# A change to a kernel

A Trainium2 kernel in Tile. Each change is traced through the code before it is run; then its result is given, and at the end why.

## The inputs

From the reference program:

~~~python
D_MODEL = 1024
BATCH = 1
SEQ = 512
DEPTH = 2
DEC_BATCH = 8
DEC_SEQ = 4
PAST_LEN = 4096
PAGE_SIZE = 128
N_MIXERS = 2
N_CONV_LAYERS = (DEPTH + 1) // 2
N_RET_LAYERS = DEPTH // 2
CONV_WIDTH = 3
N_HEADS = 4
QK_DIM = D_MODEL
HEAD_DK = QK_DIM // N_HEADS
V_DIM = 2 * D_MODEL
HEAD_DV = V_DIM // N_HEADS
RET_IN = 2 * QK_DIM + 2 * V_DIM
CHUNK = 128
D_FF = -(-8 * D_MODEL // (3 * 256)) * 256
RMS_EPS = 1e-6
GN_EPS = 1e-6
ROPE_BASE = 10000.0
kernel_name = "hybrid_shortconv_retention_decode_step"
_drawn_inputs = setup_inputs
def setup_inputs(seed: int = 0) -> dict:
    key = jax.random.key(seed)
    ks = jax.random.split(key, 16)
    nrm = jax.random.normal
    D = D_MODEL
    return {
        "x_prompt": nrm(ks[0], (BATCH, SEQ, D), jnp.float32),
        "x_sample": nrm(ks[1], (DEC_BATCH, DEC_SEQ, D), jnp.float32),
        "state_conv": nrm(ks[2], (N_CONV_LAYERS, DEC_BATCH, CONV_WIDTH - 1, D), jnp.float32),
        "state_ret": 0.5 * nrm(ks[3], (N_RET_LAYERS, DEC_BATCH, N_HEADS, HEAD_DK, HEAD_DV), jnp.float32),
        "norm_mix": 1.0 + 0.02 * nrm(ks[4], (DEPTH, D), jnp.float32),
        "norm_ffn": 1.0 + 0.02 * nrm(ks[5], (DEPTH, D), jnp.float32),
        "conv_w_in": nrm(ks[6], (N_CONV_LAYERS, D, 3 * D), jnp.float32) * D ** -0.5,
        "conv_w": nrm(ks[7], (N_CONV_LAYERS, CONV_WIDTH, D), jnp.float32) * CONV_WIDTH ** -0.5,
        "conv_w_out": nrm(ks[8], (N_CONV_LAYERS, D, D), jnp.float32) * D ** -0.5,
        "ret_w_in": nrm(ks[9], (N_RET_LAYERS, D, RET_IN), jnp.float32) * D ** -0.5,
        "ret_gn": 1.0 + 0.02 * nrm(ks[10], (N_RET_LAYERS, V_DIM), jnp.float32),
        "ret_w_out": nrm(ks[11], (N_RET_LAYERS, V_DIM, D), jnp.float32) * V_DIM ** -0.5,
        "ffn_w_gate": nrm(ks[12], (DEPTH, D, D_FF), jnp.float32) * D ** -0.5,
        "ffn_w_up": nrm(ks[13], (DEPTH, D, D_FF), jnp.float32) * D ** -0.5,
        "ffn_w_down": nrm(ks[14], (DEPTH, D_FF, D), jnp.float32) * D_FF ** -0.5,
        "final_norm": 1.0 + 0.02 * nrm(ks[15], (D,), jnp.float32),
    }
def setup_inputs(seed=0):
    import zlib
    import numpy as np
    out = dict(_drawn_inputs(seed))
    spreads = {}
    factors = {'norm_ffn': 3.157, 'ret_gn': 7.439, 'final_norm': 2.848}
    for name, (base, spread) in spreads.items():
        noise = np.random.default_rng([zlib.crc32(name.encode()), seed]).standard_normal(out[name].shape)
        drawn = base * np.exp(spread * noise) if base else spread * noise
        out[name] = __import__('jax').numpy.asarray(drawn.astype(out[name].dtype))
    for name, factor in factors.items():
        out[name] = (out[name] * factor).astype(out[name].dtype)
    return out
~~~

## The kernel

This version passes the check below. Parts that the changes do not touch are left out, as marked.

~~~python
import itertools
from contextlib import ExitStack
import concourse.bass as bass
import concourse.tile as tile
from concourse import mybir
from concourse._compat import with_exitstack
F32 = mybir.dt.float32
F32R = mybir.dt.float32r
AF = mybir.ActivationFunctionType
ALU = mybir.AluOpType
P = 128
D = 1024
KT = D // P
SEQ = 512
NB = 8
DS = 4
NS = NB * DS
NSLOT = NB * (2 + DS)
T = SEQ + NS
TS = NSLOT + SEQ
HT = T // 2
NH = 4
DV = 512
FF = 2816
FJ = FF // P
HJ = FJ // 2
KP = KT // 2
# ... lines 28 to 37 left out
AHEAD = (1, 2)
QAHEAD = (2, 3)
# ... lines 40 to 43 left out
def hybrid_decode_kernel(ctx: ExitStack, tc: tile.TileContext, a: dict, o: dict):
    nc = tc.nc
    const = ctx.enter_context(tc.tile_pool(name="const", bufs=1))
    resid = ctx.enter_context(tc.tile_pool(name="resid", bufs=1))
    wts = ctx.enter_context(tc.tile_pool(name="wts", bufs=3))
    uid = [0]
    def nm(s):
        uid[0] += 1
        return f"{s}_{uid[0]}"
    ps = ctx.enter_context(tc.tile_pool(name="ps", bufs=2, space=bass.MemoryType.PSUM))
    kinds, at = ["m"], [0]
# ... lines 55 to 61 left out
        return ps.tile([P, 2, 512], F32, tag="mm", name=nm("mm"), bufs=2)
    def bank():
        return ps.tile([P, 512], F32, tag="sm", name=nm("sm"), bufs=4)
# ... lines 65 to 77 left out
    columns = [(mask_p, slice(0, 512)), (where_p, slice(800, 1312)), (mask_r, slice(1312, NCONST)), (rest, slice(512, 800))]
# ... lines 79 to 93 left out
        return vec[:, 72 + kt : 73 + kt]
    x = [resid.tile([P, T], F32, tag=f"x{k}", name=f"x{k}") for k in range(KT)]
# ... lines 96 to 103 stand in the diff
    fe = resid.tile([P, 4, NH], F32, tag="fe", name="fe")
    last_load, second_load = [None], [None]
    def parts2(n, pool=None, tags=("wh", "wl")):
        return [(pool or wts).tile([P, n], F32R, tag=t, name=nm(t)) for t in tags]
    def load_piece(src, n, parts=False, sw=None, keep=None, adding=False):
# ... lines 109 to 114 left out
        def load(c=slice(0, n), queue=nc.sync):
            last_load[0] = queue.dma_start(w[:, c], src[:, c])
        def parted(c=slice(0, n)):
            if adding:
                return (split_adding if adding is True else mixed)(wh, wl, w, src)
            return split(wh[:, c], wl[:, c], w[:, c])
        if keep is not None:
            keep.append(w)
# ... lines 123 to 132 left out
    def project(pt, wh, wl, off, ah, al, first=True, last=True, ks=None, hfs=(0, 1), weave=iter(())):
        ks = list(ks or range(len(ah)))
        for k in ks:
            c = slice(off + k * P, off + (k + 1) * P)
            for i, (w, act) in enumerate(((wh, ah), (wh, al), (wl, ah))):
# ... lines 138 to 145 left out
            next(weave, None)
# ... lines 147 to 150 left out
    def split(dh, dl, src):
        h = nc.scalar.activation(dh, src, AF.Copy)
        last_low[0] = nc.vector.tensor_sub(dl, src, dh.bitcast(F32))
        return h
# ... lines 155 to 210 left out
        for _ in range(rest):
# ... lines 212 to 219 left out
        for _ in range(n):
# ... lines 221 to 227 left out
        for _ in range(n):
# ... lines 229 to 231 left out
        for _ in steps:
# ... lines 233 to 254 left out
    def weights7(src1, src2, sw, n, adding=False, spare=None, first=1, fourth=False, whole=False, later=(), held=None, guard=()):
        order = (first, 1 - first)
        two = {i: wts.tile([P, 2 * n], F32, tag="w", name=nm("w")) for i in order[: 1 if fourth else 2]}
# ... lines 258 to 303 left out
    class Job:
# ... lines 305 to 308 left out
        weave = iter(())
# ... lines 310 to 364 left out
        def middle(self, nxt=None):
            if not self.order:
                self.parted(nxt)
                nxt = None
# ... lines 369 to 388 left out
    def run(jobs, order, after, steps, ahead=False, guard=False, between=None):
        last_third[0] = None
        jobs[0].order = order
        jobs[0].begin()
        jobs[0].weave = jobs[1].weave = steps
        for i, job in enumerate(jobs):
            nxt = jobs[i + 1] if i + 1 < len(jobs) else None
            if nxt is not None:
                if guard and last_third[0] is not None:
                    nxt.places["guard"] = [last_third[0]] + ([made7["low4"]] if i == 1 else [])
                nxt.prepare()
            if between and i == 0:
                between()
            apart = i == 0 and (ahead or not order)
            job.middle(nxt if apart else None)
            if nxt is not None and not (i == 0 and ahead):
                nxt.begin()
            job.end()
            after(i)
    last_add, last_third, last_copy = [None], [None], [None]
    def summed(dst, finish):
        def take(what, src):
            d = dst()
            first = {"u1": d[:, 0, :HT], "u2": d[:, 0, HT:], "p5": d[:, 1, HT:]}
            more = {"c11": first["u1"], "c12": first["u2"], "u3": first["p5"]}
# ... lines 414 to 422 left out
    with ExitStack() as c0:
        low = c0.enter_context(tc.tile_pool(name="cv0", bufs=1, reuse_waits="tile"))
        sw = c0.enter_context(tc.tile_pool(name="cvs", bufs=1, reuse_waits="tile"))
        tp = c0.enter_context(tc.tile_pool(name="cv", bufs=4, reuse_waits="tile"))
        one = c0.enter_context(tc.tile_pool(name="cv1", bufs=1, reuse_waits="tile"))
        high = c0.enter_context(tc.tile_pool(name="cv2", bufs=1, side="right", reuse_waits="tile"))
        R2 = halves(sqlast)
        st = mask_p[:, : KT * NB * 2].rearrange("p (k b s) -> p k b s", k=KT, b=NB)
# ... lines 431 to 475 left out
        def products(f, js, weave=iter(())):
            pts = []
            for j in js:
                wh, wl = load_piece(a["cvin"][3 * f + j], KT * P, sw=sw if 3 * f + j == 3 else None)
                pt = psum()
                project(pt, wh, wl, 0, xh, xl, weave=weave)
                pts.append(pt)
            return pts
# ... lines 484 to 501 left out
        def temp(tag, n=T):
            return tp.tile([P, 2 * TS], F32, tag="t", name=nm(tag))[:, : 2 * n].rearrange("p (a b) -> p a b", a=2)
# ... lines 504 to 533 left out
            yhh = low.tile([P, 2, T], F32R, tag=f"y{f // 2}", name=nm("yh"))
            (split if f == KT - 2 else split_adding)(yhh, yll[:, f : f + 2, :], b)
            yh.extend(yhh[:, i, :] for i in range(2))
        yh = []
        yll = high.tile([P, KT, T], F32R, tag="yl", name="yl")
        yl = [yll[:, k, :] for k in range(KT)]
# ... lines 540 to 594 left out
        turn = [0]
        pair[1] = c2
        jobs = [job(f, j) for f in range(2, KT, 2) for j in (1, 2, 0) if f > 2 or j != 1]
# ... lines 598 to 626 left out
    def ffn(layer, next_gain, then=None):
        with ExitStack() as c1:
            tp = c1.enter_context(tc.tile_pool(name=f"ff{layer}", bufs=4, reuse_waits="tile"))
            sw = c1.enter_context(tc.tile_pool(name=f"sw{layer}", bufs=1, reuse_waits="tile"))
            fp = c1.enter_context(tc.tile_pool(name=f"ffp{layer}", bufs=2, reuse_waits="tile"))
            one = c1.enter_context(tc.tile_pool(name=f"ffo{layer}", bufs=1, reuse_waits="tile"))
# ... lines 633 to 643 left out
            turned, waiting = {}, []
# ... lines 645 to 652 left out
            def tail(m, g, u):
# ... lines 654 to 669 left out
                waiting.append(sums)
# ... lines 671 to 704 left out
            def gate_up(m):
# ... lines 706 to 710 left out
                def gate(what, src):
# ... lines 712 to 753 left out
            def down(ms, order):
                ah, al = group_acts(ms)
                held = {m % KP for m in ms if m < HJ - 1}
                g = len(ms)
                older = [k for k in range(2 * g) if k % g < g - 1]
# ... lines 759 to 780 left out
            jobs, behind = [], {}
# ... lines 782 to 807 left out
            def after(i):
                if i in behind:
                    later[behind[i]]()
# ... lines 811 to 820 left out
    def final(ms, acts, group_weights, fp, tp):
# ... lines 822 to 824 left out
        def products(hf, weave=iter(())):
            c = slice(hf * HT, (hf + 1) * HT)
            for n in range(KT - LATE, KT):
                wh, wl = ws[n - KT + LATE]
                pt = [None, None]
                pt[hf] = bank()
                project(pt, wh, wl, 0, ah, al, hfs=(hf,), weave=weave if n == KT - LATE + 1 else iter(()))
                nc.vector.tensor_add(x[n][:, c], x[n][:, c], half(pt, hf)[:, :HT])
                square_sum(n, tp, "gu", 4, c=c, add=nc.vector, join=not hf)
                yield
# ... lines 835 to 841 left out
        def scale(hf):
# ... lines 843 to 856 left out
            with tc.issue_after(first_product[0].ins) if hf else ExitStack():
# ... lines 858 to 860 left out
            for i, at in enumerate((0, P, HT - P)):
# ... lines 862 to 870 left out
        def idle(n, ins):
            with tc.issue_after(ins):
                wm = bank()
                for _ in range(n):
                    last_spread[0] = nc.tensor.matmul(wm[:, :P], ones, ones, start=True, stop=True)
        drain(products(0))
        first = scale(0)
        second = products(1, itertools.islice(behind(first, 0), 3))
# ... lines 879 to 897 left out
    dram = ctx.enter_context(tc.tile_pool(name="dram", bufs=1, space=bass.MemoryType.DRAM))
    qk_made = [dram.tile([P, 2, T], F32, tag=f"qk{w}", name=nm("qkm")) for w in range(2)]
# ... lines 900 to 905 stand in the diff
        ws = [load_piece(a["rtqk"][0, 2 + dt], KT * P) for dt in range(2)]
        pts = [psum() for _ in ws]
        for part in (MADE[:KP], MADE[KP:]):
            for (wh, wl), pt in zip(ws, pts):
                first = part[0] == MADE[0]
                project(pt, wh, wl, 0, xh, xl, first, not first, ks=part, weave=iter(()) if first else steps)
        qs = []
        for dt in range(2):
            qw = load_piece(a["rtqk"][0, dt], KT * P, adding="half")
            qs.append(psum() if dt else [bank(), bank()])
            project(qs[dt], *qw, 0, xh, xl, weave=steps)
        drain(steps)
        made = [tp.tile([P, 2, T], F32, tag="gu", name=nm("qk")) for _ in range(2)]
        for which, two in ((1, pts), (0, qs)):
            for dt, pt in enumerate(two):
                each(lambda p, d: nc.scalar.activation(d, p, AF.Copy), pt, halves(made[which][:, dt, :]))
            nc.scalar.dma_start(qk_made[which], made[which])
        ft = tp.tile([P, 3, P], F32, tag="gu", name=nm("ft"))
# ... lines 924 to 927 left out
        def factors():
            pt = bank()
            nc.tensor.transpose(pt[:, : 4 * NH], ft[: 4 * NH, 0, :], ident[: 4 * NH, : 4 * NH])
            nc.tensor.transpose(pt[:, 4 * NH : 5 * NH], ft[:NH, 1, :], ident[:NH, :NH])
            tab = pt[:, : 4 * NH].rearrange("p (t h) -> p t h", h=NH)
            ri = ft[:, 2, :4]
            nc.gpsimd.tensor_tensor(ri, rN[:, :4], expo[:, 6:7].to_broadcast([P, 4]), op=ALU.pow)
            scale, back = [r.unsqueeze(2).to_broadcast([P, 4, NH]) for r in (rN[:, :4], ri)]
            nc.vector.tensor_mul(fv[:, :4, :], tab, scale)
            nc.vector.tensor_scalar(
                fv[:, 4, :], pt[:, 4 * NH : 5 * NH], rN[:, 5:6], rN[:, 5:6], op0=ALU.mult, op1=ALU.mult
            )
            nc.vector.tensor_mul(fe, tab, back)
            nc.vector.scalar_tensor_tensor(fe, fe, 256.0 * EPS, fe, op0=ALU.mult, op1=ALU.mult)
            nc.vector.tensor_mul(fv[:, :4, :], fv[:, :4, :], scale)
        sums = {}
        for i, k in enumerate(MADE[::2]):
            f = fp.tile([P, 4, HT], F32, tag="f", name=nm("f"))
            with ExitStack() as order:
# ... lines 947 to 957 left out
            split(*sums[k], f)
        def operand(k, which):
            if which in (1, 2, 3):
                kt, c = k + (KP if which > 1 else 0), slice(HT, T) if which == 3 else slice(0, HT)
                return xh[kt][:, c], xl[kt][:, c]
# ... lines 963 to 965 left out
        turn = [0]
        def spare():
            turn[0] += 1
            pool, tag = ((sw, "w4"), (wp, "snap"))[turn[0] % 2]
            return lambda: pool.tile([P, KP * P], F32, tag=tag, name=nm("w4"))
        pending = []
        def flush():
            while pending:
                with tc.issue_after(last_first[0].ins):
                    pending.pop(0)()
        def gates(h, n):
            made = {}
            def tile2():
                if not made:
                    made[0] = tp.tile([P, 2, T], F32, tag="gu", name=nm("gate"))
                return made[0]
            def gate(what, src):
                g = tile2()
                if what == "c11":
                    flush()
                elif what == "c21":
                    nc.scalar.activation(g[:, 1, :HT], src, AF.Copy)
                    def shaped():
                        r = R.rearrange("p a b -> p (a b)").unsqueeze(1).to_broadcast([P, 2, T])
                        nc.vector.tensor_mul(g, g, r)
                        nc.scalar.activation(g, g, AF.Silu)
                        for i in range(2):
                            nc.scalar.activation(g[:, i, :], g[:, i, :], AF.Copy, scale=g_ret(h * 4 + n + i))
                        nc.scalar.dma_start(gate_made[h][:, n : n + 2, :], g)
                    pending.append(shaped)
            def qk(what, src):
                g = tile2()
                if what == "c11":
# ... lines 999 to 1020 stand in the diff
        wide("m")
        vp = c2.enter_context(tc.tile_pool(name="rtv", bufs=1, reuse_waits="tile"))
        qp = c2.enter_context(tc.tile_pool(name="rtq", bufs=1, reuse_waits="tile"))
        kp = c2.enter_context(tc.tile_pool(name="rtk", bufs=1, reuse_waits="tile"))
        tp = c2.enter_context(tc.tile_pool(name="rt", bufs=2, reuse_waits="tile"))
        one = c2.enter_context(tc.tile_pool(name="rt1", bufs=1, reuse_waits="tile"))
        sp = c2.enter_context(tc.tile_pool(name="st", bufs=3, reuse_waits="tile"))
# ... lines 1028 to 1035 left out
        place = one.tile([P, 4], F32, tag="place", name="place")
        nc.vector.tensor_reduce(
            place, ident.rearrange("p (g q c) -> p q g c", g=4, q=4), axis=mybir.AxisListType.XY, op=ALU.add
# ... lines 1039 to 1041 left out
        def signs():
            both = one.tile([P, 1], F32, tag="both", name="both")
            nc.gpsimd.tensor_tensor(both, place[:, 0:1], place[:, 2:3], op=ALU.add)
            nc.gpsimd.tensor_tensor(sign[:, 0:1], both, place[:, 1:2], op=ALU.subtract)
            nc.gpsimd.tensor_tensor(both, place[:, 0:1], place[:, 1:2], op=ALU.add)
            nc.gpsimd.tensor_tensor(sign[:, 1:2], both, place[:, 2:3], op=ALU.subtract)
            nc.gpsimd.tensor_tensor(sign[:, 2:4], mask_r, sign[:, 1:2].to_broadcast([P, 2]), op=ALU.mult)
            nc.gpsimd.tensor_tensor(low_k, mask_r, place[:, 2:3].to_broadcast([P, 2]), op=ALU.mult)
        xs = one.tile([P, KT, NS], F32, tag="xs", name="xs")
        for kt in range(KT):
# ... lines 1052 to 1066 stand in the diff
                    nc.sync.dma_start(t, src)
            for t, c in (columns[0], columns[2]):
# ... lines 1069 to 1072 left out
            with tc.issue_after(last_mixed[0].ins):
                for hf in range(2):
                    c = slice(hf * HT, (hf + 1) * HT)
                    t = kp.tile([P, 2, HT], F32, tag="rt0", name=nm("rt0"), bufs=1)
                    rotate(st["rot"][1][:, :, c], t[:, 0, :], t[:, 1, :], c)
                rotate(st["rot"][0], *products())
                nc.vector.tensor_add(put, where_p[:, :P], where_p[:, P : 2 * P])
        v2_split = [None]
        def qk_project(h, st, which, dt, inside=None):
            wh, wl, load, parted = load_piece(a["rtqk"][h, which * 2 + dt], KT * P, parts=True)
            load()
            with tc.issue_after(v2_split[0].ins) if dt else ExitStack():
                parted()
            pt = [bank(), bank()] if inside else psum()
            if inside:
                project(pt, wh, wl, 0, xh, xl, last=False, ks=range(KP + 2))
                inside()
                project(pt, wh, wl, 0, xh, xl, first=False, ks=range(KP + 2, KT))
            else:
                project(pt, wh, wl, 0, xh, xl)
            r = st["rot"][which]
            if dt == 0:
                st["rt"] = products()
            for d, by in ((st["rt"][1 - dt], sin), (r[:, dt, :], cos)):
                each(lambda p, d, f: nc.vector.tensor_mul(d, p, f), pt, halves(d), halves(by))
            if dt:
# ... lines 1099 to 1113 stand in the diff
            th, tl = both[:, 0, :, :], both[:, 1, :, :]
            split(th, tl, r[:, :, :SEQ])
            st["qk"[which]] = (th, tl)
        def swapped(second, shape, dtype, name):
            return (tp if second else vp).tile(shape, dtype, tag="gate" if second else "vyl", name=nm(name), bufs=1)
        def by_sequence(t):
            return t.rearrange("p (b s) -> p b s", s=DS)
        def value(h, st):
            pv = [bank() for _ in range(4)]
            pvs = psum()
            raw = []
            for c in range(4):
                wh, wl = load_piece(a["rtv"][h, c], 2 * DV, keep=raw)
                for k2 in range(2):
                    kt = 2 * c + k2
                    cw = slice(k2 * DV, (k2 + 1) * DV)
                    for tt in range(4):
                        ts_, out = token_tiles(tt), pv[tt]
                        nc.tensor.matmul(out, xh[kt][:, ts_], wh[:, cw], start=(kt == 0), stop=False)
                        nc.tensor.matmul(out, xh[kt][:, ts_], wl[:, cw], start=False, stop=False)
                        last = nc.tensor.matmul(out, xl[kt][:, ts_], wh[:, cw], start=False, stop=(kt == KT - 1))
# ... lines 1135 to 1137 left out
                if c % 2:
                    with tc.issue_after(last.ins):
                        for g in range(4):
                            kt = 2 * c - 2 + g
                            nc.tensor.matmul(
                                pvs[g * NS : (g + 1) * NS, 0, :], xs[:, kt, :],
                                raw[kt // 2][:, kt % 2 * DV : (kt % 2 + 1) * DV],
# ... lines 1145 to 1152 stand in the diff
                        by_sequence(gs), by_sequence(R[:, 1, HT - NS :]), fq[:, h, :].unsqueeze(1).to_broadcast([P, NB, DS])
                    )
                    sample_scores(h, st, pvs[:, 1, :])
                    for dt in range(2):
                        qsrc = st["rot"][0][:, dt, SEQ:].rearrange("p (g r s) -> p g r s", g=4, r=2)
                        for r in range(2):
                            nc.vector.scalar_tensor_tensor(
                                qm[:, dt, :, r, 4 * r : 4 * r + 4], qsrc[:, :, r, :], _gamma(h) ** 4,
# ... lines 1161 to 1168 stand in the diff
                v4[:, 1, :], pvs[:, 0, :], fv[:, 4, h : h + 1], v4[:, 0, :].bitcast(F32), op0=ALU.mult, op1=ALU.subtract
            )
            def placed():
                with tc.issue_after(last_product[0].ins) if h in AHEAD else ExitStack():
                    for i in range(2):
                        nc.tensor.matmul(pvs[:, 1, :], put, v4[:, i, :], start=(i == 0), stop=(i == 1))
                vt = kp.tile([P, DV], F32R, tag="rt0", name=nm("vt"), bufs=1)
                vs = st["vs"] = qp.tile([P, DV], F32R, tag="vs", name=nm("vs"), bufs=1)
                v2_split[0] = nc.scalar.activation(vt, pvs[:, 1, :], AF.Copy, scale=sign[:, 0:1])
                nc.vector.scalar_tensor_tensor(
                    vs, pvs[:, 1, :], place[:, 1:2], vt.bitcast(F32), op0=ALU.mult, op1=ALU.add
                )
            st["placed"] = placed
            if h not in AHEAD:
                placed()
            vh = vp.tile([P, 4, DV], F32R, tag="vyh", name=nm("vh"), bufs=1)
            vl = swapped(h == 1, [P, 4, DV], F32R, "vl")
# ... lines 1186 to 1192 left out
        def keys(h, st, placed):
            krot = st["rot"][1]
# ... lines 1195 to 1201 left out
            knh = tp.tile([P, 2, 512], F32R, tag="skh", name=nm("knh"), bufs=1)
            knl = tp.tile([P, 2, 512], F32R, tag="skl", name=nm("knl"), bufs=1)
            split(knh, knl, pt)
            for dt in range(2):
                nc.tensor.transpose(placed[:, token_tiles(dt)], kpl[:, dt].rearrange("p g q c -> p (g q c)"), ident)
            kns = st["kns"] = tp.tile([P, 2, 2 * P], F32R, tag="kns", name=nm("kns"), bufs=1)
            kt = tp.tile([P, 2, 2 * P], F32R, tag="rt1", name=nm("kt"), bufs=1)
            for r in range(2):
                nc.scalar.activation(kt[:, r, :], placed[:, : 2 * P], AF.Copy, scale=sign[:, 2 + r : 3 + r])
# ... lines 1211 to 1216 left out
        def state(h, st, c):
            knh, knl = st["kn"]
            vh, vl = st["v"]
            if c == 0:
                st["state"] = [bank(), bank()]
                st["mid"] = [
                    tp.tile([P, 2, DV], F32R, tag=t, name=nm("mid"), bufs=1) for t in ("rot0", "mid")
# ... lines 1224 to 1238 left out
        def gate_tile(st, n):
            return st["gate"][n // 2][:, n % 2, :] if len(st["gate"]) > 1 else st["gate"][0][:, n, :]
# ... lines 1241 to 1268 left out
        last_normal = [None]
# ... lines 1270 to 1330 left out
            nc.vector.tensor_mul(ss, ss, st["gs"])
# ... lines 1332 to 1338 left out
        def states_load(h, st, i):
            r, dt = RD[i]
            S = st["S"][i] = sp.tile([P, 4, DV], F32, tag="S", name=nm("S"))
            st["loaded"] = nc.sync.dma_start(S, rets_in[r, h, dt])
        def sample_outputs(h, st, i, behind=None):
# ... lines 1344 to 1353 left out
        last_update = [None]
        def states_update(h, st, i, behind=None):
            r, dt = RD[i]
            S, vs, kns = st["S"][i], st["vs"], st["kns"]
            pus = [psum() for _ in range(2)]
            with tc.issue_after(last_product[0].ins):
                for g in range(4):
                    gs = slice(32 * g, 32 * g + 32)
# ... lines 1362 to 1364 left out
            for w, pu in enumerate(pus):
                Si = S[:, 2 * w : 2 * w + 2, :]
                with tc.issue_after(behind.ins) if behind else ExitStack():
                    last_update[0] = nc.vector.scalar_tensor_tensor(
                        Si, Si, _gamma(h) ** 4, pu, op0=ALU.mult, op1=ALU.add
                    )
            with tc.issue_after(st["loaded"].ins):
                nc.sync.dma_start(rets_out[r, h, dt], S)
        def gated_parts(st):
            yhh = vp.tile([P, 4, T], F32R, tag="vyh", name=nm("yh"), bufs=1)
            yll = vp.tile([P, 4, T], F32R, tag="vyl", name=nm("yl"), bufs=1)
            yh = [yhh[:, n, :] for n in range(4)]
            yl = [yll[:, n, :] for n in range(4)]
            for n in range(4):
                split(yh[n], yl[n], gate_tile(st, n))
# ... lines 1380 to 1396 stand in the diff
            pt = [bank(), bank()] if single else psum()
            steps = (step() if step else None for step in weave)
            project(pt, *held["w"], n % 2 * 4 * P, *held["y"], last=add, weave=steps)
            if add:
                residual(n, pt)
            else:
                held[n] = pt
        def last_project(h, st):
            y = gated_parts(st)
            ws = {}
            for n in (0, 1, 4, 5, 2, 3, 6, 7):
                if n >= 6:
                    held_project(h, n, False)
                if n % 2 == 0:
                    w = load_piece(a["rtout"][h, n // 2], 2 * 4 * P, adding="half" if n == 6 else n > 0)
                pt = held[n] if n in held else psum()
                project(pt, *w, n % 2 * 4 * P, *y, first=n not in held)
                residual(n, pt)
        st = qk_places(0)
        qk_loaded(st)
        fq = one.tile([P, NH, DS], F32, tag="fq", name="fq")
        nc.sync.dma_start(fq, a["gtab"][:, :, 0, SEQ : SEQ + DS].rearrange("h p s -> p h s"))
# ... lines 1419 to 1434 stand in the diff
            with tc.issue_after(last_load[0].ins) if h == 0 else ExitStack():
                for i in range(1, 3):
                    states_load(h, st, i)
            fill(0)
            state(h, st, 0)
            fill(1)
# ... lines 1441 to 1449 stand in the diff
            first = [inner(h, st, it) for it in range(2)] if h in AHEAD else []
            with tc.issue_after(last_product[0].ins) if h in AHEAD else ExitStack():
# ... lines 1452 to 1487 stand in the diff
            sample_outputs(h, st, 3)
            yn2 = normalized(p2, fe[:, 2, h : h + 1])
# ... lines 1490 to 1492 left out
            def inside():
                if not more:
                    with tc.issue_after(last_update[0].ins):
                        st["yn3"] = normal(p3, last, scale, "rt1")
                with tc.issue_after(last_product[0].ins):
                    gated(h, st, yn2, 2)
# ... lines 1499 to 1506 stand in the diff
            def last_pair(h=h, st=st, yns=yns):
                with tc.issue_after(last_product[0].ins):
                    gated_pair(h, st, (yns, 4), (st["yn3"], 3))
            if more:
                nxt["pair"] = last_pair
            else:
                held_project(h, 1, False, weave=iter((last_pair,)))
                last_project(h, st)
            older, st = st, nxt
    ffn(1, None)
def _tables(np):
# ... lines 1518 to 1521 left out
    rope = np.stack([np.cos(ang), np.sin(ang)]).astype(np.float32)
    tp, ts = np.arange(SEQ), np.tile(np.arange(DS), NB)
    gtab = np.zeros((NH, 2, T))
    for h in range(NH):
        g = _gamma(h)
        gtab[h, 0] = np.concatenate([g ** (tp - (SEQ - 1.0)), g ** (ts - (DS - 1.0))])
        gtab[h, 1] = np.concatenate([g ** (SEQ - 1.0 - tp), g ** (DS - 1.0 - ts)]) / 16.0
# ... lines 1529 to 1537 left out
    place = (j[None] % 32) // 8
    for w, at in enumerate(((0, 2), (1,), (0, 1), (2,))):
        cb[:NS, 800 + w * P : 800 + (w + 1) * P] = here & np.isin(place, at)
    for r in range(2):
        cb[:, 1312 + r] = (j % 8) // 4 == r
    return rope, gtab, cb
def kernel(**inputs):
# ... lines 1545 to 1556 left out
    rope, gtab, cb = _tables(np)
# ... lines 1558 to 1585 left out
    st = w["state_conv"][0].reshape(NB, 2, KT, P).transpose(3, 2, 0, 1)
    rets = w["state_ret"][0].reshape(NB, NH, 2, P, DV)
    ins = {
        "xT": xs.T.reshape(KT, P, T), "vec": vec, "cb": cb, "st": st, "cvin": cvin,
        "cvout": pieces(w["conv_w_out"][0], KT), "ffgu": gu, "ffdn": dn, "rope": rope, "gtab": gtab,
        "rtqk": np.concatenate([q, k], axis=1), "rtv": rtv, "rtg": rtg, "rtout": rout, "rets": rets,
    }
# ... lines 1593 to 1620 left out
~~~

## The check

Each version is built for the chip and then run in the instruction-level simulator with its race detector on. The run must end, and the outputs must be finite and agree with the reference within bounds. A version can fail by a data race, a semaphore race, a deadlock, NaN or inf, wrong values, a read of memory that it has not written, or a refusal by the build. The simulator fills memory that was never written with NaN and refuses most reads of bytes that still belong to an earlier tile. Tile gives a tile its slot at its first write; tiles of one tag take their slots in the order in which the code first writes them, while other ready work may be reordered; a deadlock over slots is found when the kernel is built. The race detector takes semaphore waits and drains, with what follows from them, as order. Queue order serves between TensorE's matmuls and transposes, except in the row-tile case below; on another engine it does not order a compute instruction's write after an earlier compute instruction's read, whatever the distance. It also counts as data races, when nothing orders them, two engines on one PSUM bank and 32-partition quadrant, reads included; two matmuls from different row tiles of one tiling mode into one bank and quadrant; and two Pool instructions in which different Q7 cores both read or both write the same 16 partitions, the cores being counted from each operand's start partition. A wait on an engine's compute instruction covers its earlier compute instructions. Most reads of SBUF or PSUM bytes last written under another tensor's name are refused, padding included.

## Change 1, to the kernel above

~~~diff
--- before.py
+++ after.py
@@ -96,8 +96,8 @@
     parts = resid.tile([P, 2 * KT, T], F32R, tag="parts", name="parts")
     xh, xl = [[parts[:, i * KT + k, :] for k in range(KT)] for i in range(2)]
     blocks_of_parts = parts.rearrange("p a (b c) -> p (a b) c", b=2)
-    sqacc = resid.tile([P, T], F32, tag="sqacc", name="sqacc")
-    sqlast = resid.tile([P, T], F32, tag="sqlast", name="sqlast")
+    squares = resid.tile([P, 2, T], F32, tag="squares", name="squares")
+    sqacc, sqlast = squares[:, 0, :], squares[:, 1, :]
     R = resid.tile([P, 2, HT], F32, tag="R", name="R")
     rN = resid.tile([P, 6], F32, tag="rN", name="rN")
     fv = resid.tile([P, 5, NH], F32, tag="fv", name="fv")
@@ -900,6 +900,16 @@
     k_made = {h: dram.tile([P, 2, T], F32, tag=f"k{h}", name=nm("km")) for h in range(1, NH)}
     q_made = {h: dram.tile([P, 2, T], F32, tag=f"q{h}", name=nm("qm")) for h in QAHEAD}
     gate_made = {h: dram.tile([P, 4, T], F32, tag=f"g{h}", name=nm("gm")) for h in range(NH)}
+    cos, sin = sqacc, sqlast
+    def rotate(r, t0, t1, c=slice(0, T)):
+        nc.vector.tensor_mul(t1, r[:, 0, :], sin[:, c])
+        nc.vector.tensor_mul(r[:, 0, :], r[:, 0, :], cos[:, c])
+        nc.vector.tensor_mul(t0, r[:, 1, :], sin[:, c])
+        nc.vector.tensor_mul(r[:, 1, :], r[:, 1, :], cos[:, c])
+        turned(r, t0, t1)
+    def turned(r, t0, t1):
+        nc.vector.tensor_sub(r[:, 0, :], r[:, 0, :], t0)
+        nc.vector.tensor_add(r[:, 1, :], r[:, 1, :], t1)
     def ahead(tp, fp, sw, operand_tiles, wp):
         wide("m")
         steps = rms_scale(True, [bank(), bank()])
@@ -999,22 +1009,34 @@
                     flush()
                 elif what == "c21":
                     nc.scalar.activation(g[:, 1, :HT], src, AF.Copy)
-                    nc.scalar.dma_start((q_made if n == "q" else k_made)[h], g)
+                    def turn():
+                        two = [fp.tile([P, 5, HT], F32, tag="f", name=nm("rt")) for _ in range(2)]
+                        rotate(g, *[t[:, :2, :].rearrange("p a b -> p (a b)") for t in two])
+                        nc.scalar.dma_start((q_made if n == "q" else k_made)[h], g)
+                    pending.append(turn)
             if n in ("q", "k"):
                 at = 2 * (n == "k")
                 return Job([a["rtqk"][h, at + i] for i in range(2)], operand, sw, summed(tile2, qk), third, spare=spare(), first=0)
             return Job([a["rtg"][h, n + i] for i in range(2)], operand, sw, summed(tile2, gate), third, spare=spare(), first=0)
-        made_here = [
-            (0, 0), (0, 2), (1, "k"), (1, 0), (1, 2), (2, "k"), (2, "q"), (2, 0), (2, 2), (3, "k"), (3, "q"), (3, 0), (3, 2)
+        jobs = [
+            gates(*hn)
+            for hn in (
+                (0, 0), (0, 2), (1, "k"), (1, 0), (1, 2), (2, "k"), (2, 0), (2, "q"), (2, 2), (3, "k"), (3, 0), (3, "q"), (3, 2)
+            )
         ]
-        jobs = [gates(*hn) for hn in made_here]
         for one_job in jobs[1::2]:
             one_job.places["fourth"] = True
-        for one_job, (h, n) in zip(jobs, made_here):
-            if h > 1 and n in ("q", "k") or one_job in jobs[-2:]:
-                one_job.places["whole"] = True
+        for one_job in jobs[-2:]:
+            one_job.places["whole"] = True
         jobs[0].prepare()
-        run(jobs, (2, 5, 6), lambda i: factors() if i == 1 else None, iter(()))
+        def after(i):
+            if i == 0:
+                with tc.issue_after(last_load[0].ins):
+                    for j, t in enumerate((cos, sin)):
+                        nc.sync.dma_start(t, a["rope"][j])
+            elif i == 1:
+                factors()
+        run(jobs, (2, 5, 6), after, iter(()))
         flush()
     ffn(0, lambda kt: g_mix(1, kt), ahead)
     with ExitStack() as c2:
@@ -1052,15 +1074,11 @@
             nc.vector.tensor_scalar_mul(xs[:, kt, :], x[kt][:, SEQ:], g_mix(1, kt))
         def grouped(t):
             return t.rearrange("p (g c) -> p g c", g=4)
-        cos, sin = sqacc, sqlast
-        for i, t in enumerate((cos, sin)):
-            nc.sync.dma_start(t, a["rope"][i])
         def token_tiles(tt):
             return slice(tt * P, (tt + 1) * P)
         def qk_places(h):
-            return {"rot": [
-                pool.tile([P, 2, T], F32, tag=f"rot{w}", name=nm("rot"), bufs=1) for w, pool in enumerate((tp, kp))
-            ]}
+            rot = tp.tile([P, 2, T], F32, tag="rot0", name=nm("rot"), bufs=1)
+            return {"rot": [rot, squares if h in QAHEAD else kp.tile([P, 2, T], F32, tag="rot1", name=nm("rot"), bufs=1)]}
         def qk_loaded(st):
             for t, src in ((st["rot"][1], qk_made[1]), (st["rot"][0], qk_made[0])):
                 with tc.issue_after((second_load if src is qk_made[1] else last_load)[0].ins):
@@ -1099,15 +1117,6 @@
                 turned(r, *st["rt"])
         def products():
             return [pool.tile([P, T], F32, tag=f"rt{i}", name=nm("rt"), bufs=1) for i, pool in enumerate((kp, tp))]
-        def rotate(r, t0, t1, c=slice(0, T)):
-            nc.vector.tensor_mul(t1, r[:, 0, :], sin[:, c])
-            nc.vector.tensor_mul(r[:, 0, :], r[:, 0, :], cos[:, c])
-            nc.vector.tensor_mul(t0, r[:, 1, :], sin[:, c])
-            nc.vector.tensor_mul(r[:, 1, :], r[:, 1, :], cos[:, c])
-            turned(r, t0, t1)
-        def turned(r, t0, t1):
-            nc.vector.tensor_sub(r[:, 0, :], r[:, 0, :], t0)
-            nc.vector.tensor_add(r[:, 1, :], r[:, 1, :], t1)
         def qk_split(h, st, which):
             r = st["rot"][which]
             both = qp.tile([P, 2, 2, SEQ], F32R, tag=f"qkhl{which}", name=nm("qkhl"), bufs=1)
@@ -1145,8 +1154,9 @@
                                 start=(c == 1), stop=(c == 3), skip_group_check=True,
                             )
                 if c == 1:
-                    with tc.issue_after(last_normal[0].ins) if h else ExitStack():
-                        qk_split(h, st, 1)
+                    if h not in QAHEAD:
+                        with tc.issue_after(last_normal[0].ins) if h else ExitStack():
+                            qk_split(h, st, 1)
                     qk_split(h, st, 0)
                     gs = st["gs"] = one.tile([P, NS], F32, tag="gs", name=nm("gs"), bufs=1)
                     nc.vector.tensor_mul(
@@ -1161,8 +1171,10 @@
                                 gs.rearrange("p (g r s) -> p g r s", g=4, r=2)[:, :, r, :], op0=ALU.mult, op1=ALU.mult,
                             )
                     keys(h, st, pvs[:, 1, P:])
-                    if h in AHEAD:
+                    if h:
                         held_parts(h, older)
+                    if h in QAHEAD:
+                        qk_split(h, st, 1)
             v4 = tp.tile([P, 2, DV], F32R, tag="mid", name=nm("v4"), bufs=1)
             nc.scalar.activation(v4[:, 0, :], pvs[:, 0, :], AF.Copy, scale=fv[:, 4, h : h + 1])
             nc.vector.scalar_tensor_tensor(
@@ -1380,17 +1392,12 @@
             return yh, yl
         held = {}
         def held_parts(h, st):
-            if h in AHEAD:
-                yh = [kp.tile([P, 2, T], F32R, tag=t, name=nm("oldh"), bufs=1) for t in ("gt", "rot1")]
-                yl = swapped(h == 2, [P, 4, T], F32R, "oldl")
-                for i, t in enumerate(yh):
-                    c = slice(2 * i, 2 * i + 2)
-                    split(t, yl[:, c, :], st["gate"][0][:, c, :])
-                held["y"] = [t[:, n, :] for t in yh for n in range(2)], [yl[:, n, :] for n in range(4)]
-            else:
-                for n in range(4):
-                    split(xh[n], xl[n], gate_tile(st, n))
-                held["y"] = xh[:4], xl[:4]
+            yh = [kp.tile([P, 2, T], F32R, tag=t, name=nm("oldh"), bufs=1) for t in ("gt", "rot1")]
+            yl = swapped(h > 1, [P, 4, T], F32R, "oldl")
+            for i, t in enumerate(yh):
+                c = slice(2 * i, 2 * i + 2)
+                split(t, yl[:, c, :], st["gate"][0][:, c, :])
+            held["y"] = [t[:, n, :] for t in yh for n in range(2)], [yl[:, n, :] for n in range(4)]
         def held_project(h, n, add=True, single=False, weave=()):
             if n % 2 == 0:
                 held["w"] = load_piece(a["rtout"][h - 1, n // 2], 2 * 4 * P, adding=not add and n > 0)
@@ -1419,16 +1426,11 @@
         older = None
         for h in range(NH):
             more = h + 1 < NH
-            def fill(n):
-                if h in AHEAD:
-                    for i in range(2):
-                        held_project(h, (0, 4, 2, 6)[n] + i)
-                        if n == i == 0:
-                            st["placed"]()
-                elif not more and n % 2:
-                    if n == 1:
-                        held_parts(h, older)
-                    held_project(h, 2 + n // 2)
+            def fill(place):
+                for n in {1: ((0,), (1,), (2,), (3, 4)), 2: ((0,), (1,), (2,), (3, 4)), 3: ((), (2,), (), (3,))}.get(h, ((),) * 4)[place]:
+                    held_project(h, n)
+                    if n == 0:
+                        st["placed"]()
             value(h, st)
             st["S"] = {}
             states_load(h, st, 0)
@@ -1441,9 +1443,8 @@
             state(h, st, 1)
             for c in range(2):
                 scores(h, st, c)
-            if h == 0:
-                st["gate"] = [swapped(True, [P, 4, T], F32, "gate")]
-                nc.sync.dma_start(st["gate"][0], gate_made[0])
+            st["gate"] = [qp.tile([P, 4, T], F32, tag="qkhl1", name=nm("gate"), bufs=1) if h else swapped(True, [P, 4, T], F32, "gate")]
+            nc.sync.dma_start(st["gate"][0], gate_made[h])
             fill(2)
             sample_outputs(h, st, 0)
             states_update(h, st, 0)
@@ -1452,36 +1453,22 @@
                 fill(3)
             filled = last_product[0]
             first = first or [inner(h, st, it) for it in range(2)]
-            if h in AHEAD:
-                st["gate"] = [swapped(h == 2, [P, 4, T], F32, "gate")]
             if more:
                 nxt = qk_places(h + 1)
                 k_loaded = nc.sync.dma_start(nxt["rot"][1], k_made[h + 1])
             with tc.issue_after(k_loaded.ins) if h in AHEAD else ExitStack():
                 states_load(h, st, 3)
-            if h in AHEAD:
-                with tc.issue_after(st["loaded"].ins):
-                    nc.sync.dma_start(st["gate"][0], gate_made[h])
-            elif not more:
-                st["gate"] = [
-                    pool.tile([P, 2, T], F32, tag=t, name=nm("gate"), bufs=1) for pool, t in ((qp, "qkhl1"), (kp, "gt"))
-                ]
-                for i, t in enumerate(st["gate"]):
-                    nc.sync.dma_start(t, gate_made[h][:, 2 * i : 2 * i + 2, :])
             yn0 = normalized(first[0], fe[:, 0, h : h + 1])
             yn1 = normalized(first[1], fe[:, 1, h : h + 1])
             sample_outputs(h, st, 1, filled)
             states_update(h, st, 1)
-            if more:
-                with tc.issue_after(last_update[0].ins):
-                    rotate(nxt["rot"][1], *products())
             sample_outputs(h, st, 2)
             p2 = inner(h, st, 2)
             with tc.issue_after(last_product[0].ins):
-                if more:
+                if h == 0:
                     qk_project(h + 1, nxt, 0, 0)
                 else:
-                    held_project(h, 4)
+                    held_project(h, 5 if more else 4)
             with tc.issue_after(last_product[0].ins):
                 gated_pair(h, st, (yn0, 0), (yn1, 1))
             p3 = inner(h, st, 3)
@@ -1499,8 +1486,12 @@
                 if more:
                     st["yn3"] = normal(p3, last, scale)
                 states_update(h, st, 3, last_normal[0])
-            if more:
+            if h == 0:
                 qk_project(h + 1, nxt, 0, 1, inside)
+            elif more:
+                nc.sync.dma_start(nxt["rot"][0], q_made[h + 1])
+                held_project(h, 6, single=True, weave=(None, inside))
+                held_project(h, 7)
             else:
                 held_project(h, 5, single=True)
                 held_project(h, 0, False, single=True, weave=iter((inside,)))
~~~

### Trace

1. The diff in order.
   - `sqacc`, `sqlast` become two views of one resid tile `squares` [P,2,T].
   - `cos, sin`, `rotate` and `turned` move to kernel scope.
   - The `qk` jobs of `ahead` now append `turn`, which rotates `g` with two `fp` tiles of tag "f" before the DMA to `k_made`/`q_made`.
   - The job list is reordered and fewer jobs have "whole". `after(0)` loads the rope tables.
   - `qk_places` gives `squares` as `rot[1]` for heads 2 and 3.
   - `value` moves `qk_split(h, st, 1)` behind `held_parts` for heads 2 and 3, and head 3 now calls `held_parts` there.
   - `held_parts` uses kp "gt", "rot1" and a swapped tile for heads 1 to 3.
   - `fill` gets a table. The gate tile moves to qp "qkhl1" for h ≥ 1.
   - The k rotation is removed. Heads 1 and 2 project pieces 5, 6 and 7 where `qk_project` stood, and load `rot[0]` from `q_made`.

2. Views: `squares[:, 0, :]` is [128,544], the shape `sqacc` had. Slicing on such views has a counterpart in `xh` from `parts`. The byte count is unchanged, 2 × 2176 = 4352.

3. Names: could `def turn()` break `turn[0] += 1` in `spare`? `turn` in `qk` is local to `qk`, and `spare` closes over the list of `ahead`. `rotate` calls `turned` at run time and both are kernel locals. The question closes.

4. The rope load overwrites norm sums. `after(0)` writes `squares` after job 0. `drain(steps)` has already traced the norm steps, so their reads precede the DMA in the code and Tile orders the write after them. The first `turn` belongs to job 2, `(1, "k")`, and is flushed at job 3's "c11", so the tables are written under this name before that read. Later readers are `qk_loaded` (head 0) and `qk_project(1, ...)` in trip h=0; both want rope values.

5. The rotation itself. `two` is two tiles [P,5,272], of which `t[:, :2, :]` gives 544 contiguous values, equal to T. The order is t1 = r0·sin, r0 = r0·cos, t0 = r1·sin, r1 = r1·cos, r0 − t0, r1 + t1; each r half is read before it is overwritten. `turned` reads only written bytes. Tag "f" has two slots and two tiles live, so one `turn` fits, and the earlier "f" tiles in `ahead` end in `split`. Whether 5 rows enlarge the tag from the visible 4 depends on left-out lines; the possible growth is 2 × 1088 bytes. All operands are SBUF fp32 on VectorE. The "c21" write of `g[:, 1, :HT]` was formerly followed directly by a DMA of all of `g`, so the other quarters are written by then.

6. Is every k and q rotated once? Heads 1 to 3 have k rotated in `ahead`, and the main-loop `rotate(nxt["rot"][1], ...)` is gone. Head 0 still rotates in `qk_loaded` from raw `qk_made`. Head 1's q goes through `qk_project` with dt 0 and 1, as `h == 0` selects. Heads 2 and 3 take q rotated from `q_made`. Each is rotated exactly once. The last flush covers the final pending entry.

7. `squares` as k. In trip h=1, `k_loaded` writes `squares` with `k_made[2]`; the last cos/sin reader is `qk_project(1, ..., 1)` of trip 0. In trip h=2, `k_made[3]` overwrites it after `keys` and `qk_split(2, st, 1)` inside `value`. Tile records both as write-after-read on one tile. The final `ffn(1)` reuses it as sums after head 3.

8. Slot "qkhl1". Trip 1: K(1) is split and read by `scores`, then gate(1) is written by DMA. Trip 2: `held_parts(2, older)` reads gate(1), then `qk_split(2, st, 1)` writes K(2): release precedes demand. If the split stood first it would wait on a tile whose readers come later; the condition `h not in QAHEAD` prevents that. Trip 3 is the same with gate(2), and gate(3) is read by `gated_parts` at the end. `keys` and `sample_scores` now run before that split. `keys` starts from `krot = st["rot"][1]`; its lines 1195-1201 are left out. The sample columns are absent from the SEQ-only split. Could `inner` need K after `scores`? The old head 3 already put gates into "qkhl1" before `inner(h, st, 2)`; for tiles 0 and 1 the body is left out. A late reader would only delay the gate DMA.

9. Held parts. Head 1: `oldh` in "gt" and "rot1", `oldl` in "vyl", while `vl` of head 1 is in tp "gate", free after gate(0) is split. Heads 2 and 3: `oldl` in tp "gate", `vl` in "vyl". They now live until piece 7. "rot1" is not wanted in trips 1 and 2, because heads 2 and 3 use `squares`. "gt" has no other printed user in that span. Head 3's `gated_parts` takes "vyh" and "vyl", disjoint from all three.

10. `fill` counts. Heads 1 and 2: 0, 1, 2, 3, 4, then 5, 6, 7: eight residual adds, each once. `held["w"]` from n=4 serves 5, with no load between. Head 3: 2, 3, 4, 5 added, and 0, 1, 6, 7 kept in `held` for `last_project`. `placed` follows n=0 on heads 1 and 2, as before, and head 3 calls it in `value`.

11. Weave: `(None, inside)` is fed through a generator; with four k steps the second `next` runs `inside`. The project holds two banks of tag "sm", as `qk_project` with `inside` did, so `states_update` still has both "mm" pairs. Piece 7 takes a pair afterwards and finishes it in `residual`.

12. `rot0`: state's mids use it; the `q_made` DMA comes after `inner(h, st, 3)` in code, later than the old first write. The DMA reads a DRAM tile written by the scalar queue. The Trainium skill says only a completion semaphore orders two DMAs; Tile supplies it for tracked tiles.

13. Space: "qkhl1" grows from 2·2·512·4 = 8192 to 4·544·4 = 8704 bytes, 512 more. The total cannot be formed from the printed lines.

14. Forecast: the riskiest new access is K(2) into the slot of gate(1), closed by `held_parts` preceding `qk_split(h, st, 1)` for `QAHEAD`. No printed line leads to a failure. What remains is space, or a slot conflict over "gt" or "f" in left-out lines. A pass is expected.

Verdict before the run: it passes the check (chance of passing: 73 in 100).

### Result

The version passed the check. It also gave the right result on a Trainium2 chip.

## Why change 1 passed

A near version deadlocked:

~~~text
DeadlockException: Deadlock detected!
Tile gs_1390_10918 (needed by I-10919, InstTensorTensor from kernel.py::1152) is waiting for a slot of tag 'gs' of pool 'rt1' (bufs=1); all of that tag's slots are held by gs_1275_10215.
Tile rot_1218_9897 (needed by I-9898, InstDMACopy from kernel.py::1459) is waiting for a slot of tag 'rot1' of pool 'rtk' (bufs=1); all of that tag's slots are held by oldh_1169_9550.
Tile w_1289_10289 (needed by I-10292, InstDMACopy from kernel.py::116) is waiting for a slot of tag 'w' of pool 'wts' (bufs=3); all of that tag's slots are held by w_1266_10134, w_1270_10175, w_1286_10259.
[cut]
~~~

From that version to this one (the hunks that bear on the fault; 6 others are left out):

~~~diff
--- before.py
+++ after.py
@@ -97,6 +97,6 @@
     xh, xl = [[parts[:, i * KT + k, :] for k in range(KT)] for i in range(2)]
     blocks_of_parts = parts.rearrange("p a (b c) -> p (a b) c", b=2)
-    sqacc = resid.tile([P, T], F32, tag="sqacc", name="sqacc")
-    sqlast = resid.tile([P, T], F32, tag="sqlast", name="sqlast")
+    squares = resid.tile([P, 2, T], F32, tag="squares", name="squares")
+    sqacc, sqlast = squares[:, 0, :], squares[:, 1, :]
     R = resid.tile([P, 2, HT], F32, tag="R", name="R")
     rN = resid.tile([P, 6], F32, tag="rN", name="rN")
@@ -901,4 +901,14 @@
     q_made = {h: dram.tile([P, 2, T], F32, tag=f"q{h}", name=nm("qm")) for h in QAHEAD}
     gate_made = {h: dram.tile([P, 4, T], F32, tag=f"g{h}", name=nm("gm")) for h in range(NH)}
+    cos, sin = sqacc, sqlast
+    def rotate(r, t0, t1, c=slice(0, T)):
+        nc.vector.tensor_mul(t1, r[:, 0, :], sin[:, c])
+        nc.vector.tensor_mul(r[:, 0, :], r[:, 0, :], cos[:, c])
+        nc.vector.tensor_mul(t0, r[:, 1, :], sin[:, c])
+        nc.vector.tensor_mul(r[:, 1, :], r[:, 1, :], cos[:, c])
+        turned(r, t0, t1)
+    def turned(r, t0, t1):
+        nc.vector.tensor_sub(r[:, 0, :], r[:, 0, :], t0)
+        nc.vector.tensor_add(r[:, 1, :], r[:, 1, :], t1)
     def ahead(tp, fp, sw, operand_tiles, wp):
         wide("m")
@@ -1000,20 +1010,32 @@
                 elif what == "c21":
                     nc.scalar.activation(g[:, 1, :HT], src, AF.Copy)
-                    nc.scalar.dma_start((q_made if n == "q" else k_made)[h], g)
+                    def turn():
+                        two = [fp.tile([P, 5, HT], F32, tag="f", name=nm("rt")) for _ in range(2)]
+                        rotate(g, *[t[:, :2, :].rearrange("p a b -> p (a b)") for t in two])
+                        nc.scalar.dma_start((q_made if n == "q" else k_made)[h], g)
+                    pending.append(turn)
             if n in ("q", "k"):
                 at = 2 * (n == "k")
                 return Job([a["rtqk"][h, at + i] for i in range(2)], operand, sw, summed(tile2, qk), third, spare=spare(), first=0)
             return Job([a["rtg"][h, n + i] for i in range(2)], operand, sw, summed(tile2, gate), third, spare=spare(), first=0)
-        made_here = [
-            (0, 0), (0, 2), (1, "k"), (1, 0), (1, 2), (2, "k"), (2, "q"), (2, 0), (2, 2), (3, "k"), (3, "q"), (3, 0), (3, 2)
+        jobs = [
+            gates(*hn)
+            for hn in (
+                (0, 0), (0, 2), (1, "k"), (1, 0), (1, 2), (2, "k"), (2, 0), (2, "q"), (2, 2), (3, "k"), (3, 0), (3, "q"), (3, 2)
+            )
         ]
-        jobs = [gates(*hn) for hn in made_here]
         for one_job in jobs[1::2]:
             one_job.places["fourth"] = True
-        for one_job, (h, n) in zip(jobs, made_here):
-            if h > 1 and n in ("q", "k") or one_job in jobs[-2:]:
-                one_job.places["whole"] = True
+        for one_job in jobs[-2:]:
+            one_job.places["whole"] = True
         jobs[0].prepare()
-        run(jobs, (2, 5, 6), lambda i: factors() if i == 1 else None, iter(()))
+        def after(i):
+            if i == 0:
+                with tc.issue_after(last_load[0].ins):
+                    for j, t in enumerate((cos, sin)):
+                        nc.sync.dma_start(t, a["rope"][j])
+            elif i == 1:
+                factors()
+        run(jobs, (2, 5, 6), after, iter(()))
         flush()
     ffn(0, lambda kt: g_mix(1, kt), ahead)
@@ -1053,13 +1075,9 @@
         def grouped(t):
             return t.rearrange("p (g c) -> p g c", g=4)
-        cos, sin = sqacc, sqlast
-        for i, t in enumerate((cos, sin)):
-            nc.sync.dma_start(t, a["rope"][i])
         def token_tiles(tt):
             return slice(tt * P, (tt + 1) * P)
         def qk_places(h):
-            return {"rot": [
-                pool.tile([P, 2, T], F32, tag=f"rot{w}", name=nm("rot"), bufs=1) for w, pool in enumerate((tp, kp))
-            ]}
+            rot = tp.tile([P, 2, T], F32, tag="rot0", name=nm("rot"), bufs=1)
+            return {"rot": [rot, squares if h in QAHEAD else kp.tile([P, 2, T], F32, tag="rot1", name=nm("rot"), bufs=1)]}
         def qk_loaded(st):
             for t, src in ((st["rot"][1], qk_made[1]), (st["rot"][0], qk_made[0])):
@@ -1420,14 +1427,9 @@
         for h in range(NH):
             more = h + 1 < NH
-            def fill(n):
-                if h in AHEAD:
-                    for i in ((0, 1), (), (4,), (5, 2))[n]:
-                        held_project(h, i)
-                        if i == 0:
-                            st["placed"]()
-                elif not more and n % 2:
-                    if n == 1:
-                        held_parts(h, older)
-                    held_project(h, 2 + n // 2)
+            def fill(place):
+                for n in {1: ((0,), (1,), (2,), (3, 4)), 2: ((0,), (1,), (2,), (3, 4)), 3: ((), (2,), (), (3,))}.get(h, ((),) * 4)[place]:
+                    held_project(h, n)
+                    if n == 0:
+                        st["placed"]()
             value(h, st)
             st["S"] = {}
@@ -1460,29 +1459,15 @@
             with tc.issue_after(k_loaded.ins) if h in AHEAD else ExitStack():
                 states_load(h, st, 3)
-            if h in AHEAD:
-                with tc.issue_after(st["loaded"].ins):
-                    nc.sync.dma_start(st["gate"][0], gate_made[h])
-            elif not more:
-                st["gate"] = [
-                    pool.tile([P, 2, T], F32, tag=t, name=nm("gate"), bufs=1) for pool, t in ((qp, "qkhl1"), (kp, "gt"))
-                ]
-                for i, t in enumerate(st["gate"]):
-                    nc.sync.dma_start(t, gate_made[h][:, 2 * i : 2 * i + 2, :])
             yn0 = normalized(first[0], fe[:, 0, h : h + 1])
             yn1 = normalized(first[1], fe[:, 1, h : h + 1])
             sample_outputs(h, st, 1, filled)
             states_update(h, st, 1)
-            if more:
-                with tc.issue_after(last_update[0].ins):
-                    rotate(nxt["rot"][1], *products())
             sample_outputs(h, st, 2)
             p2 = inner(h, st, 2)
             with tc.issue_after(last_product[0].ins):
-                if h in AHEAD:
-                    held_project(h, 3)
-                elif more:
+                if h == 0:
                     qk_project(h + 1, nxt, 0, 0)
                 else:
-                    held_project(h, 4)
+                    held_project(h, 5 if more else 4)
             with tc.issue_after(last_product[0].ins):
                 gated_pair(h, st, (yn0, 0), (yn1, 1))
@@ -1502,11 +1487,10 @@
                     st["yn3"] = normal(p3, last, scale)
                 states_update(h, st, 3, last_normal[0])
-            if h in AHEAD:
-                held_project(h, 6)
+            if h == 0:
+                qk_project(h + 1, nxt, 0, 1, inside)
+            elif more:
                 nc.sync.dma_start(nxt["rot"][0], q_made[h + 1])
-                held_project(h, 7, single=True, weave=(None, inside))
-                rotate(nxt["rot"][0], *products())
-            elif more:
-                qk_project(h + 1, nxt, 0, 1, inside)
+                held_project(h, 6, single=True, weave=(None, inside))
+                held_project(h, 7)
             else:
                 held_project(h, 5, single=True)
~~~

The change could most easily have broken at kp tag "rot1", one slot. `held_parts` puts half of the old gates' high parts there, and on heads 1 and 2 their last reader is now `held_project(h, 7)`, written after `nc.sync.dma_start(nxt["rot"][1], k_made[h + 1])`. The line that keeps this right is `squares if h in QAHEAD else kp.tile(...)`: the next k of heads 2 and 3 goes into a resident tile and asks for no "rot1" slot.

The near version kept `for w, pool in enumerate((tp, kp))` and also ended with piece 7. Its message names that pair: `rot_1218_9897`, needed by I-9898, a DMA copy, waits for "rot1", held by `oldh_1169_9550`. The circle likely closes through `states_load(h, st, 3)`, issued after `k_loaded.ins`. The waits on "gs" and "w" are likely consequences.

Taking `squares` requires cos and sin to be finished: `turn` rotates the k of heads 1 to 3 in `ahead`, and the last `qk_project` is in trip 0. The kernel before the change also kept `oldh` in "rot1", but its `fill` issued all eight pieces before `qk_places(h + 1)`. A slot frees only when all accesses of its holder are done, and by the check such a deadlock is found at build.

The trace in hindsight. The forecast was right. Step 9 decided it: `"rot1" is not wanted in trips 1 and 2, because heads 2 and 3 use squares`, with step 7 showing that cos and sin are no longer read by then. Step 14 instead named the slot "qkhl1" as the riskiest place; that reasoning holds, but the near version stuck at "rot1". 

The result shows only that what the hidden lines left open does no harm: the size of tag "f" in step 5, the reads inside `keys` and `inner` in step 8, and the space total in step 13. Step 4's ordering of the norm sums and step 7's remark on `ffn(1)` also rested on left-out lines.

To carry over. When a change moves the last reader of a tile in a one-slot tag past the next first write of that tag, and that reader depends on the write or on work behind it, check that the later tile has another home, and that this home's old contents have no reader left.
